# A change to a kernel

A Trainium2 kernel in raw Bass. Each change is traced through the code before it is run; then its result is given, and at the end why.

## The inputs

From the reference program:

~~~python
D_MODEL = 1024
BATCH = 1
SEQ = 128
DEPTH = 1
DEC_BATCH = 1
DEC_SEQ = 512
PAST_LEN = 128
GRID_W = 64
HEAD_DIM = 64
N_Q_HEADS = 8
N_KV_HEADS = 2
GQA_GROUP = N_Q_HEADS // N_KV_HEADS
D_ATTN = N_Q_HEADS * HEAD_DIM
D_KV = N_KV_HEADS * HEAD_DIM
RWKV_HEAD = 64
N_RWKV_HEADS = 8
D_RWKV = N_RWKV_HEADS * RWKV_HEAD
DECAY_LORA = 32
AAA_LORA = 32
GATE_LORA = 96
D_RWKV_IN = 3 * D_RWKV + 2 * DECAY_LORA + 2 * AAA_LORA + GATE_LORA
D_IN = D_ATTN + 2 * D_KV + D_RWKV_IN
D_MIX = D_ATTN + D_RWKV
RWKV_SPLITS = [D_RWKV, 2 * D_RWKV, 3 * D_RWKV, 3 * D_RWKV + 2 * DECAY_LORA, 3 * D_RWKV + 2 * DECAY_LORA + 2 * AAA_LORA]
N_GROUPS = 4
EXPERTS_PER_GROUP = 4
N_EXPERTS = N_GROUPS * EXPERTS_PER_GROUP
TOP_K_FINE = 2
D_EXPERT = 512
Q_BLOCK = 128
ROPE_THETA = 10000.0
NORM_EPS = 1e-6
GN_EPS = 64e-5
DECAY_SCALE = 0.6065306597
kernel_name = 'hymba_gqa_rwkv7_hmoe_diffusion_step'
~~~

The reference program's inputs, by name, type and shape:

~~~text
x_prompt: float32 [1, 128, 1024]
x_sample: float32 [1, 512, 1024]
cache_k: float32 [1, 1, 128, 2, 64]
cache_v: float32 [1, 1, 128, 2, 64]
state_rwkv: float32 [1, 1, 2, 8, 64, 64]
c: float32 [1, 1024]
c_ctx: float32 [1024]
w_mod: float32 [1, 1024, 6144]
b_mod: float32 [1, 6144]
norm1_g: float32 [1, 1024]
norm2_g: float32 [1, 1024]
w_in: float32 [1, 1024, 2528]
mu_shift: float32 [1, 2, 1760]
q_norm_g: float32 [1, 64]
k_norm_g: float32 [1, 64]
w0: float32 [1, 2, 512]
w_lora_up: float32 [1, 2, 32, 512]
a0: float32 [1, 2, 512]
a_lora_up: float32 [1, 2, 32, 512]
g_lora_up: float32 [1, 96, 512]
k_k: float32 [1, 512]
k_a: float32 [1, 512]
r_k: float32 [1, 8, 64]
ln_x_g: float32 [1, 512]
ln_x_b: float32 [1, 512]
w_out: float32 [1, 1024, 1024]
router_c: float32 [1, 1024, 4]
router_c_b: float32 [1, 4]
router_f: float32 [1, 1024, 16]
router_f_b: float32 [1, 16]
exp_gate: float32 [1, 16, 1024, 512]
exp_up: float32 [1, 16, 1024, 512]
exp_down: float32 [1, 16, 512, 1024]
~~~

## The kernel

This version passes the check below. Parts that the changes do not touch are left out, as marked.

~~~python
from contextlib import ExitStack
import numpy as np
import concourse.bass as bass
from concourse import mybir
F32 = mybir.dt.float32
I32 = mybir.dt.int32
ACT = mybir.ActivationFunctionType
ALU = mybir.AluOpType
AX = mybir.AxisListType
P = 128
D = 1024
KT = D // P
T_CTX, T_LAT = 128, 512
T = T_CTX + T_LAT
NTT = T // P
# ... lines 16 to 21 left out
D_RWKV = 512
NC4 = D_RWKV // P
# ... lines 24 to 26 left out
C = 64
NCH = T // C
DS = 0.6065306597
NG, EPG, NE = 4, 4, 16
FE = 512
QROWS = 32
CAPQ = (4, 3, 5, 2, 2, 4, 2, 2, 4, 3, 3, 3, 3, 4, 2, 2)
FIXED = (1, 0)
RANK_OF = (14, 15, 0, 8, 9, 1, 10, 11, 2, 4, 5, 6, 7, 3, 12, 13)
NR = sum(CAPQ) // 4
NOV = 12
SPARE_ROW = NE * T
EPS = 1e-6
GN_EPS = 64e-5
GRID_W = 64
BIG = 3.0e38
_CONST = {}
def _const_cols():
    at = 0
    for name, n in (("ident", P), ("sel", 2 * P), ("istack", C), ("upto", 2 * P), ("blockones", P),
                    ("spare", P), ("eye32", 32), ("eye16", 256),
                    ("rope_c", 4 * HD), ("rope_s", 4 * HD), ("nsel", 40), ("bsel", NTT * P),
                    ("ones", P), ("stricttri", P), ("prio", 4), ("tile_iota", NE), ("expert_row", NE),
                    ("tie", NE), ("rank_of", NE), ("cap_rows", NE), ("out_row", NE), ("gain_rows", 1)):
# ... lines 51 to 61 stand in the diff
    q = np.arange(P)
    half, pos = q // C, q % C
    put("ident", np.eye(P))
    put("istack", pos[:, None] == np.arange(C)[None])
# ... lines 66 to 71 left out
    s, t = pos[:, None], np.arange(C)[None]
    later = np.stack([(t > s), (t < s)], 1).astype(np.float32)
    incl = np.stack([(t >= s), (t <= s)], 1).astype(np.float32)
    cross = (s // 32 != t // 32).astype(np.float32)[:, None]
# ... lines 76 to 81 stand in the diff
    inv = (10000.0 ** (-np.arange(0, hh, 2, dtype=np.float32) / hh)).astype(np.float32)
    tok = np.arange(T_LAT)
    rc = np.zeros((T_LAT, HD), np.float32)
    rs = np.zeros((T_LAT, HD), np.float32)
# ... lines 86 to 108 left out
class Chain:
    def __init__(self, eng, sem):
        self.eng, self.sem, self.n = eng, sem, 0
    def __call__(self, ins):
        self.n += 1
        ins.then_inc(self.sem, 1)
        self.eng.wait_ge(self.sem, self.n)
def build(nc, x_prompt, x_sample, cache_k, cache_v, state_rwkv, c, c_ctx, w_mod, b_mod, norm1_g, norm2_g, w_in,
# ... lines 117 to 120 left out
    with ctx:
        phase_sems = []
        def sem(name):
            one = nc.alloc_semaphore(name)
            phase_sems.append(one)
            return one
        top = [0]
        arena = ctx.enter_context(nc.sbuf_tensor("arena", [P, 53000], F32))
        ps = ctx.enter_context(nc.psum_tensor("ps", [P, 8, 512], F32))
        def view(at, *shape):
            n = int(np.prod(shape))
            assert at + n <= 53000, (at, n)
            v = arena[:, at:at + n]
            if len(shape) == 1:
                return v
            names = "abcdef"[:len(shape)]
            return v.rearrange("p (%s) -> p %s" % (" ".join(names), " ".join(names)), **dict(zip(names, shape)))
# ... lines 138 to 149 left out
        ident, istack, ones, blockones = cst("ident"), cst("istack"), cst("ones"), cst("blockones")
        stricttri = cst("stricttri")
        eye32 = cst("eye32")
        mask_s = view(_CONST["bsel"][0], 2, 2, 2 * C)
# ... lines 154 to 161 left out
        LORA_AT = top[0]
# ... lines 163 to 171 left out
        wsel = take(2, NTT)
        slot_f = take(2, NTT)
        COND_AT = top[0]
        cond32 = take(KT, 35)
        vcache = take(P)
        back_i = ctx.enter_context(nc.sbuf_tensor("back_i", [P, 2 * NTT], I32))
# ... lines 178 to 180 left out
        CB = top[0]
        rws = view(CB, NET, T)
        qk = view(CB + NET * T, NTT, D_ATTN + D_KV)
        vv = view(CB + NET * T + NTT * (D_ATTN + D_KV), NTT, D_KV)
        R = CB + NET * T + NTT * D_QKV
        attn_d = nc.dram_tensor("attn_scratch", (P, NC4 * T), F32, kind="Internal").ap()
        bonus_d = nc.dram_tensor("bonus_scratch", (P, NC4 * T), F32, kind="Internal").ap()
        xg_d = nc.dram_tensor("gathered_tokens", (SPARE_ROW + P, D), F32, kind="Internal").ap()
        yg_d = nc.dram_tensor("expert_outputs", ((NR + NOV) * P, D), F32, kind="Internal").ap()
        mod_d = nc.dram_tensor("mod_scratch", (2, 4 * D), F32, kind="Internal").ap()
        MIX_SUMS_END = R + 4 * T + T + PAST + 8 * NC4 * T + 2 * NTT * D_RWKV + 24 * P + T + 120
        at = R
        xs = view(at, NTT, D); at += NTT * D
        shift1 = view(at, 2, D); gain1 = view(at + 2 * D, 2, D); at += 4 * D
        ring = view(at, 3, KT, 512); at += 3 * KT * 512
        hT = view(at, KT, T); at += KT * T
# ... lines 197 to 204 left out
        z_set, z_done = sem("ztile_set"), nc.alloc_semaphore("zero_done")
        ZERO_BEHIND = {6: range(0, 7), 7: (7,), 8: (8,), 9: (9,), 10: (10,)}
        ZERO_LATE = range(11, NE)
        def zero_region(sp, e, ztile):
            sp.dma_start(xg_d[e * T:(e + 1) * T, :].rearrange("(p b) (h n) -> p (b h) n", p=P, n=512),
                         ztile.unsqueeze(1).to_broadcast([P, 2 * NTT, 512])).then_inc(z_done, 16)
# ... lines 211 to 222 left out
        def chunk_of(what):
            kind, j = what
# ... lines 225 to 251 left out
        at = max(at, MIX_SUMS_END)
# ... lines 253 to 264 left out
        sq = qn
# ... lines 266 to 302 left out
        with nc.Block() as block:
            @block.sync
            def _(sp):
                for n, (what, slot) in enumerate(order1):
                    src, w = chunk_of(what)
                    if held_by[what]:
                        kind, j = held_by[what]
# ... lines 310 to 339 left out
            def _(pool):
                pool.memset(cond32, 0.0).then_inc(cond_zero, 1)
                pool.memset(raw, 0.0).then_inc(raw_zero, 1)
                pool.memset(ztile, 0.0).then_inc(z_set, 1)
                pool.wait_ge(h_ok, 1)
                for dst, src in small:
                    pool.dma_start(dst, src, allow_slow_non_contiguous=True).then_inc(ld_small, 16)
                for z in range(2):
                    pool.dma_start(lora_w[64 * z:64 * z + 32, :], w_lora_up[0, z]).then_inc(ld_small, 16)
                    pool.dma_start(lora_w[64 * z + 32:64 * z + 33, :], w0[0, z].unsqueeze(0)).then_inc(ld_small, 16)
                    for g in range(2):
                        pool.dma_start(lora_a[64 * g + 32 * z:64 * g + 32 * z + 32, :], a_lora_up[0, z]).then_inc(ld_small, 16)
                for g in range(2):
                    for cc in range(2):
                        pool.dma_start(brow2[4 * cc:4 * cc + 4, g, :], b_mod[0, 2048 * (1 + g):2048 * (2 + g)].rearrange(
                            "(j n) -> j n", n=512)).then_inc(ld_brow[g], 16)
                pool.wait_ge(h_ok, NTT)
                pool.memset(g2row[0:8, :], 1.0).then_inc(g2_ones, 1)
                pool.wait_ge(g2_ones, 1)
                for cc in range(2):
                    pool.dma_start(g2row[4 * cc:4 * cc + 2, :], norm2_g[0].rearrange("(j n) -> j n", n=512)).then_inc(ld_g2, 16)
# ... lines 361 to 585 left out
            def _(pe):
# ... lines 587 to 599 left out
                def h_turn(tt):
                    pe.wait_ge(h_ok, tt + 1)
                    if tt >= 2:
                        pe.wait_ge(hT_ok, tt - 1)
                    b = 2 * (tt % 2)
                    for k in range(KT):
                        mm = pe.transpose(ps[:, b + k // 4, (k % 4) * P:(k % 4 + 1) * P], htmp[:, tt % 2, k * P:(k + 1) * P], ident)
                    mm.then_inc(hT_mm, 1)
# ... lines 608 to 701 left out
        at = CHM + 8 * NC4 * T
# ... lines 703 to 708 left out
        zrow = view(53000 - 512, 512)
# ... lines 710 to 791 left out
        EARLY = 11
        first_mm, first_out, ld_mask = sem("first_diag_mm"), sem("first_diag_ok"), sem("ld_mask")
        ROUND = ((0, 1, 2), (3, 4))
        PV = 6
        with nc.Block() as block:
            @block.sync
            def _(sp):
                sp.wait_ge(z_again, 1)
                for e in ZERO_LATE:
                    zero_region(sp, e, zrow)
                sp.dma_start(xg_d[SPARE_ROW:, :].rearrange("p (h n) -> p h n", n=512), zrow.unsqueeze(1).to_broadcast([P, 2, 512])).then_inc(z_done, 16)
                sp.dma_start(yg_d[NR * P:, :].rearrange("(p b) (h n) -> p (b h) n", p=P, n=512),
                             zrow.unsqueeze(1).to_broadcast([P, 2 * NOV, 512])).then_inc(z_done, 16)
                sp.wait_ge(z_done, 16 * (NE + 2))
            @block.gpsimd
            def _(pool):
                for u in range(2):
# ... lines 809 to 815 stand in the diff
                def bonus_sums(c4):
                    pe.wait_ge(rk_ok, c4 + 1)
                    if c4:
# ... lines 819 to 945 left out
            def _(act):
# ... lines 947 to 954 left out
                def key_factors(c4):
                    act.wait_ge(siga_ok, 2 * c4 + 2)
                    for z in range(2):
                        act.activation(part(z, K_, c4), part(z, B_, c4), ACT.Identity, bias=ka1v[:, c4:c4 + 1],
                                       scale=kav[:, c4:c4 + 1]).then_inc(kf_ok, 1)
                def exps(n, p):
# ... lines 961 to 964 left out
                    last = C - 1 if z == 0 else 0
# ... lines 966 to 1138 left out
            def _(pool):
                nc.clear_and_free_semaphores(phase_sems)
# ... lines 1141 to 1224 left out
        with nc.Block() as block:
# ... lines 1226 to 1255 left out
            def _(pool):
                for s in range(STEPS):
                    if s >= 2:
                        pool.wait_ge(y_mm, s - 1)
                    u = UV[s % 2]
                    if s:
                        pool.wait_ge(u_zero, 2 * s)
                    for w in range(2):
                        for jh in range(2):
                            c_ = chunk_at(w ^ jh, s)
                            heads = rows(vt, c_ % 2)[:, c_ // 2].rearrange("q p j n -> q (p j) n")
                            pool.tensor_copy(rows(u, 1 - w)[:, w, jh::2], heads[:, jh::2]).then_inc(ld_v[s % 2], 1)
                            pool.wait_ge(ld_v[s % 2], 4 * (s // 2) + 2 * w + jh + 1)
                    for w in range(2):
                        if s or w:
                            pool.wait_ge(u_zero, 2 * s + w)
                        pool.memset(rows(u, w)[:, w], 0.0).then_inc(u_zero, 1)
                    if s == 0:
                        pool.wait_ge(u_zero, 2)
                        pool.memset(states[0], 0.0).then_inc(zeroed, 1)
                        pool.wait_ge(zeroed, 1)
            @block.tensor
            def _(pe):
# ... lines 1279 to 1289 left out
                def inner(s):
# ... lines 1291 to 1294 left out
                    for p in range(2):
                        for j in range(NC4):
                            h = p * NC4 + j
                            for z in range(2):
                                X = (T1 if z == 0 else T2)[g % 2]
# ... lines 1300 to 1583 left out
        XS = 53000 - NTT * D
        xs2 = view(XS, NTT, D)
        gate2 = view(XS - 2 * D, 2, D)
        RING, PIECE = XS - 2 * D - 9 * KT * FE, KT * FE
# ... lines 1588 to 1591 left out
        wg = [view(RING + j * PIECE, KT, FE) for j in (1, 7, 5)]
        wu = [view(RING + j * PIECE, KT, FE) for j in (2, 3, 6)]
        wd = [view(RING + j * PIECE, 4, D) for j in (8, 4, 0)]
        assert CB + HALF + 4 * D <= RING + PIECE and CB + 2 * HALF <= RING + PIECE and RING + 3 * PIECE <= CHM
        assert CHM + 2 * KT * 512 <= RING + 6 * PIECE and CHM + (NCH + 4) * CHUNK + HALF <= RING + 8 * PIECE
        ld_g, ld_u, ld_d = ([sem(f"{n}_{u}") for u in range(3)] for n in ("ld_gate_w", "ld_up_w", "ld_down_w"))
        ld_xg, y_st = [sem("ld_xg_0"), sem("ld_xg_1")], sem("y_stored")
# ... lines 1599 to 1608 left out
        xg = [view(P, D), view(CB + D, D)]
        SEGS = [[] for _ in range(NR)]
        FIRST_ROUND, LAST_ROUND = [], []
# ... lines 1612 to 1628 left out
        def small_view(*shape):
            v = view(lv[0], *shape)
            lv[0] += int(np.prod(shape))
            assert lv[0] <= LORA_AT + 4 * D_RWKV
            return v
        gmean, gvar = small_view(NCH * NC4), small_view(NCH * NC4)
        logits = small_view(NTT, NG + NE)
        mxc, m2c, gsum, m1f, m2f, e2 = (small_view(NTT) for _ in range(6))
# ... lines 1637 to 1645 left out
        sq, sq2 = small_view(NE, NE), small_view(NE, NE)
        plan_f, over_f = small_view(2, NE), small_view(1 + 2 * NOV)
        back_f, limit_f = small_view(2, NTT), small_view(2, NTT)
# ... lines 1649 to 1661 left out
        with nc.Block() as block:
# ... lines 1663 to 1685 left out
            def _(pool):
                for b, (t0, t1) in enumerate(BATCHES):
                    pool.wait_ge(slot_ok, b + 1)
                    for tt in range(t0, t1):
                        for r in range(2):
                            pool.indirect_dma_start(
                                out=xg_d, out_offset=bass.IndirectOffsetOnAxis(ap=slot_i[:, r * NTT + tt:r * NTT + tt + 1], axis=0),
                                in_=h2[tt], in_offset=None).then_inc(scattered[b], 16)
# ... lines 1694 to 1755 left out
            def _(pe):
# ... lines 1757 to 1802 left out
                def route_logits(tt):
                    cc = 0 if tt == 0 else 1
# ... lines 1805 to 1860 left out
            def _(dve):
# ... lines 1862 to 1893 left out
                def routing_weights():
                    dve.wait_ge(ld_cols, 64)
                    for cc in range(2):
                        ins = dve.tensor_tensor(shift_w[:, cc], router, mod_cols[:, 1, cc].unsqueeze(2).to_broadcast([P, KT, NG + NE]), ALU.mult)
                    ins.then_inc(rw_ok, 1)
                    for cc in range(2):
                        ins = dve.tensor_tensor(route_w[:, cc], router, mod_cols[:, 0, cc].unsqueeze(2).to_broadcast([P, KT, NG + NE]), ALU.mult)
                    ins.then_inc(rw_ok, 1)
                def base_row():
                    dve.wait_ge(base_mm, 1)
                    both = ps[:, 1, 160:160 + 2 * KT * (NG + NE)].rearrange("p (c k n) -> p c n k", c=2, k=KT)
                    for cc in range(2):
                        ins = dve.tensor_reduce(base[:, cc], both[:, cc], AX.X, ALU.add)
                    ch(ins)
                    ch(dve.tensor_tensor(base, base, rbias.unsqueeze(1).to_broadcast([P, 2, NG + NE]), ALU.add))
                def residual(tt, halves=(0, 1)):
                    cc = 0 if tt == 0 else 1
# ... lines 1911 to 1914 left out
                    for half in halves:
                        cols = slice(512 * half, 512 * half + 512)
                        dve.wait_ge(mix_mm, 2 * tt + 1 + half)
                        ch(dve.tensor_tensor(h2[tt][:, cols], ps[:, b + half, :], gate1[:, cc, cols], ALU.mult))
                        ins = dve.tensor_tensor(xs2[:, tt, cols], xs2[:, tt, cols], h2[tt][:, cols], ALU.add)
                        if half or tt == NTT - 1:
                            ins.then_inc(x2_ok if half else x2a_ok, 1)
                def scale_of(tt):
# ... lines 1923 to 1927 left out
                    dve.tensor_scalar(ssq[:, tt:tt + 1], ssq[:, tt:tt + 1], 1.0 / D, EPS, ALU.mult, ALU.add).then_inc(v2_ok, 1)
# ... lines 1929 to 1933 left out
                def normed(tt):
                    cc = 0 if tt == 0 else 1
                    ch(dve.scalar_tensor_tensor(h2[tt], xs2[:, tt, :], rstd[:, tt:tt + 1], gain2[:, cc, :], ALU.mult, ALU.mult))
                    dve.tensor_tensor(h2[tt], h2[tt], shift2[:, cc, :], ALU.add).then_inc(h2_ok, 1)
# ... lines 1938 to 1944 left out
                def choose(b, t0, t1):
                    n, ts = t1 - t0, slice(t0, t1)
                    dve.wait_ge(lg_mm, t1)
                    for tt in range(t0, t1):
                        ins = dve.scalar_tensor_tensor(logits[:, tt], ps[:, (0, 0, 1, 1, 0)[tt], tt * 32:tt * 32 + NG + NE], rstd[:, tt:tt + 1],
# ... lines 1950 to 1961 left out
                    dve.tensor_tensor(e2[:, ts], m2f[:, ts], m1f[:, ts], ALU.subtract).then_inc(d2_ok, 1)
                    for r, hot in ((0, hot1), (1, hot2)):
                        ins = dve.tensor_tensor(E12[:, r, ts].rearrange("p t (g e) -> p t g e", g=NG),
# ... lines 1965 to 1967 left out
                def place_rows(b, t0, t1):
                    n, ts = t1 - t0, slice(t0, t1)
                    dve.wait_ge(rank_mm, b + 1)
                    at, bank = rank_at(b), ps[:, 4 + b % 2]
# ... lines 1972 to 2035 left out
        yo, hid, xgT, sg, hidT = view(CB, D), view(CB + 2 * D, FE), view(P + D, KT, P), view(P + 2 * D, FE), view(LORA_AT + 4 * D_RWKV, 4, P)
        assert CB + 2 * D + FE <= RING and P + 2 * D + FE <= _CONST["prio"][0] and lv[0] <= LORA_AT + 4 * D_RWKV
        (xgT_mm, xgT_ok, g6_mm, u6_mm, sg_ok, hsg_ok, hid_ok, hT6_mm, hT6_ok, y6_mm, yo_a, yo_v) = (sem(n) for n in (
# ... lines 2039 to 2049 stand in the diff
            w = 64 if SEGS[r][0][3] == 2 else 32
            return [(QROWS * c, w, n) for n, c0, _, nq in SEGS[r] for c in range(c0, c0 + nq, w // QROWS)]
        def n_over(eng):
            return eng.value_load(over_i[0:1, 0:1], min_val=0, max_val=NOV)
        with nc.Block() as block:
# ... lines 2055 to 2060 stand in the diff
                sp.dma_start(wd[2], down_of(e)).then_inc(ld_d[2], 16)
                order = sorted((3 * FIRST_ROUND[n] + (0, 1, 5)[k], n, k) for n in range(3, NE) for k in range(3))
                for _, n, k in order:
                    r = LAST_ROUND[n - 3]
                    e = expert_at(sp, n)
                    if k == 0:
                        sp.wait_ge(g6_mm, r + 1)
                        sp.dma_start(wg[n % 3], gate_of(e)).then_inc(ld_g[n % 3], 16)
                    elif k == 1:
                        sp.wait_ge(u6_mm, r + 1)
                        sp.dma_start(wu[n % 3], up_of(e)).then_inc(ld_u[n % 3], 16)
# ... lines 2072 to 2084 stand in the diff
                            sp.wait_ge(o_gm, j + 1)
                            sp.dma_start(wg[OSLOT], gate_of(e)).then_inc(o_gate, 16)
                            sp.wait_ge(o_um, j + 1)
# ... lines 2088 to 2093 stand in the diff
                    pe.wait_ge(ld_xg[r % 2], rows_landed(r))
                    for k in range(KT):
                        mm = pe.transpose(ps[:, XT0 + k // 4, (k % 4) * P:(k % 4 + 1) * P], xg[r % 2][:, k::KT], ident)
                    mm.then_inc(xgT_mm, 1)
                def gate_up(r):
                    pe.wait_ge(xgT_ok, r + 1)
                    for w, b, landed_, done in ((wg, GA, ld_g, g6_mm), (wu, UP, ld_u, u6_mm)):
# ... lines 2101 to 2103 left out
                        for k in range(KT):
                            for c, m, n in tiles_of(r):
                                mm = pe.matmul(ps[c:c + m, b, :], xgT[:, k, c:c + m], w[n % 3][:, k, :], start=(k == 0), stop=(k == KT - 1))
                        mm.then_inc(done, 1)
                def h_turn(r):
                    pe.wait_ge(hid_ok, r + 1)
# ... lines 2110 to 2115 stand in the diff
                            pe.wait_ge(ld_d[n % 3], 16 * (n // 3 + 1))
                    pe.wait_ge(hT6_ok, r + 1)
                    if r:
                        pe.wait_ge(yo_a, r)
                        pe.wait_ge(yo_v, r)
                    for half in range(2):
                        for k in range(4):
                            for c, m, n in tiles_of(r):
                                mm = pe.matmul(ps[c:c + m, Y0 + half, :], hidT[:, k, c:c + m], wd[n % 3][:, k, half * 512:(half + 1) * 512],
                                               start=(k == 0), stop=(k == 3))
                    mm.then_inc(y6_mm, 1)
                x_turn(0)
                gate_up(0)
                x_turn(1)
                h_turn(0)
                for r in range(1, NR):
# ... lines 2132 to 2149 stand in the diff
                            mm.then_inc(o_xt, 1)
                            pe.wait_ge(o_xo, j + 1)
                            pe.wait_ge(o_gate, j * 16 + 16)
                            for k in range(KT):
                                mm = pe.matmul(ps[:, GA, :], xgT[:, k, :], wg[OSLOT][:, k, :], start=(k == 0), stop=(k == KT - 1))
                            mm.then_inc(o_gm, 1)
                            pe.wait_ge(o_up, j * 16 + 16)
                            for k in range(KT):
                                mm = pe.matmul(ps[:, UP, :], xgT[:, k, :], wu[OSLOT][:, k, :], start=(k == 0), stop=(k == KT - 1))
                            mm.then_inc(o_um, 1)
                            pe.wait_ge(o_hid, j + 1)
                            for k in range(4):
                                mm = pe.transpose(ps[:, HT, k * P:(k + 1) * P], hid[:, k::4], ident)
                            mm.then_inc(o_ht, 1)
                            pe.wait_ge(o_ho, j + 1)
                            pe.wait_ge(o_down, j * 16 + 16)
                            for half in range(2):
                                for k in range(4):
# ... lines 2168 to 2173 stand in the diff
                    act.wait_ge(g6_mm, r + 1)
                    act.activation(sg, ps[:, GA, :], ACT.Sigmoid).then_inc(sg_ok, 1)
# ... lines 2176 to 2184 stand in the diff
                        act.wait_ge(y_st, 16 * r)
                    act.activation(yo[:, 0:512], ps[:, Y0, :], ACT.Copy).then_inc(yo_a, 1)
                    act.wait_ge(yo_a, r + 1)
                    act.wait_ge(yo_v, r + 1)
                    act.dma_start(yg_d[r * P:(r + 1) * P, :], yo).then_inc(y_st, 16)
# ... lines 2190 to 2195 left out
                for r in range(1, NR):
                    sigmoid(r)
                    if r + 1 < NR:
# ... lines 2199 to 2211 stand in the diff
                            act.dma_start(xg[0], xg_d[bass.ds(row, P), :]).then_inc(o_rows, 16)
                            act.wait_ge(o_xt, j + 1)
                            act.activation(xgT, ps[:, XT0:XT0 + 2, :].rearrange("p b (k t) -> p (b k) t", t=P), ACT.Copy).then_inc(o_xo, 1)
                            act.wait_ge(o_gm, j + 2)
                            act.activation(sg, ps[:, GA, :], ACT.Sigmoid).then_inc(o_sg, 1)
                            act.wait_ge(o_ht, j + 1)
# ... lines 2218 to 2227 stand in the diff
                ch = Chain(dve, dve6)
                def wide(v, n):
                    return v.unsqueeze(1).to_broadcast([P, n, v.shape[1]])
# ... lines 2231 to 2236 left out
                def overflow_table():
                    iota = cst("tile_iota")
# ... lines 2239 to 2253 left out
                def overflow_rows(hot):
                    iota = cst("tile_iota")
# ... lines 2256 to 2268 left out
                def result_rows():
# ... lines 2270 to 2275 left out
                    ch(dve.tensor_tensor(limit_f, slot_f, limit_f, ALU.is_ge))
                    lookup(back_f, ovsum)
                    ch(dve.tensor_tensor(limit_f, limit_f, back_f, ALU.mult))
# ... lines 2279 to 2285 stand in the diff
                    ch(dve.tensor_scalar(m1f[:, ts], e2[:, ts], 1.0, None, ALU.add))
# ... lines 2287 to 2292 stand in the diff
                    dve.wait_ge(hsg_ok, r + 1)
                    dve.wait_ge(u6_mm, r + 1)
                    dve.tensor_tensor(hid, sg, ps[:, UP, :], ALU.mult).then_inc(hid_ok, 1)
                def y_out(r):
                    dve.wait_ge(y6_mm, r + 1)
                    if r:
                        dve.wait_ge(y_st, 16 * r)
                    dve.tensor_copy(yo[:, 512:], ps[:, Y0 + 1, :]).then_inc(yo_v, 1)
                hidden(0)
                hot = overflow_table()
                for r in range(1, NR):
                    hidden(r)
                    if r == 1:
                        overflow_rows(hot)
# ... lines 2307 to 2314 stand in the diff
                    with dve.Fori(0, NOV) as j:
                        with dve.If(j < more):
                            dve.wait_ge(o_sg, j + 1)
                            dve.tensor_tensor(sg, sg, ps[:, GA, :], ALU.mult).then_inc(o_hs, 1)
                            dve.wait_ge(o_hs, j + 1)
                            dve.wait_ge(o_um, j + 2)
# ... lines 2321 to 2359 stand in the diff
        'exp_gate', 'exp_up', 'exp_down']
_OUTS = [((1, T_CTX, D), 'float32'), ((1, T_LAT, D), 'float32'), ((1, 1, T_CTX, NKV, HD), 'float32'),
         ((1, 1, T_CTX, NKV, HD), 'float32'), ((1, 1, 2, 8, HD, HD), 'float32')]
# ... lines 2363 to 2379 left out
~~~

## The check

Each version is built for the chip and then run in the instruction-level simulator with its race detector on. The run must end, and the outputs must be finite and agree with the reference within bounds. A version can fail by a data race, a semaphore race, a deadlock, NaN or inf, wrong values, a read of memory that it has not written, or a refusal by the build. The simulator fills memory that was never written with NaN and refuses most reads of bytes that still belong to an earlier tile.

## Change 1, to the kernel above

~~~diff
--- before.py
+++ after.py
@@ -51,11 +51,12 @@
         _CONST[name] = (at, n)
         at += n
     _CONST["mask_s"] = (at, 8 * C)
+    _CONST["row_iota"] = (at + 8 * C, P)
     return at
 NCONST = _const_cols()
 EARLY_CONST = 3 * P
 def const_table():
-    out = np.zeros((P, NCONST + 8 * C), np.float32)
+    out = np.zeros((P, NCONST + 8 * C + P), np.float32)
     def put(name, value):
         a, n = _CONST[name]
         out[:, a:a + n] = np.asarray(value, np.float32).reshape(P, n)
@@ -76,6 +77,7 @@
     near = ((s // 32 == t // 32) & (s // 16 != t // 16)).astype(np.float32)[:, None]
     own = (half[:, None, None] == (np.arange(2)[:, None] ^ np.arange(2)[None])[None])[:, :, :, None, None]
     put("mask_s", np.where(own, np.stack([later * (cross - near), incl], 2)[:, :, None], np.stack([later, incl], 2)[:, :, None]))
+    put("row_iota", np.broadcast_to(q, (P, P)))
     put("eye32", (q % 32)[:, None] == np.arange(32)[None])
     put("eye16", np.broadcast_to(np.eye(16).reshape(1, 256), (P, 256)))
     hh = HD // 2
@@ -809,7 +811,7 @@
                     pool.wait_ge(st_row[u], 32)
                 pool.memset(zrow, 0.0).then_inc(z_again, 1)
                 pool.wait_ge(kkb_mm, NC4)
-                pool.dma_start(mask_s.rearrange("p z a n -> p (z a n)"), consts[:, NCONST:]).then_inc(ld_mask, 16)
+                pool.dma_start(mask_s.rearrange("p z a n -> p (z a n)"), consts[:, NCONST:NCONST + 8 * C]).then_inc(ld_mask, 16)
                 pool.wait_ge(ld_mask, 16)
             @block.tensor
             def _(pe):
@@ -2039,11 +2041,47 @@
             "xgT_mm", "xgT_ok", "gate_mm", "up_mm", "sig6_ok", "gsig_ok", "hid_ok", "hidT_mm", "hidT_ok", "down_mm",
             "yo_act", "yo_dve"))
         over_ok, dve6 = sem("over_ok"), sem("dve6")
-        (o_rows, o_gate, o_up, o_down, o_xt, o_xo, o_gm, o_um, o_sg, o_hs, o_hid, o_ht, o_ho, o_ym, o_ya, o_yv, o_st) = (sem(n) for n in (
+        (o_rows, o_gate, o_up, o_down, o_xt, o_xo, o_gm, o_um, o_sg, o_hs, o_hid, o_ht, o_ho, o_ym, o_ya, o_yv) = (sem(n) for n in (
             "o_rows", "o_gate_w", "o_up_w", "o_down_w", "o_turned", "o_turn_ok", "o_gate_mm", "o_up_mm", "o_sig", "o_gsig", "o_hid",
-            "o_hid_mm", "o_hidT", "o_down_mm", "o_y_act", "o_y_dve", "o_stored"))
+            "o_hid_mm", "o_hidT", "o_down_mm", "o_y_act", "o_y_dve"))
         GA, UP, XT0, HT, Y0 = 0, 1, 2, 4, 5
-        OSLOT = NE % 3
+        OSLOT = 2
+        EARLY = NR - 2
+        assert LAST_ROUND[NE - 3] == EARLY and NE % 3 == 1 and not EARLY % 2
+        iota = view(LORA_AT - P, P)
+        early_ok, ld_iota, m7_ok, dg_ok, oh_mm, oh_ok, late_mm, yl_ok, yc_ok, f_mm, y7, st7 = (sem(n) for n in (
+            "early_rows_ok", "ld_iota", "weights_by_row", "diagonals_ok", "weights_turned", "weights_by_slot", "late_down_mm",
+            "late_gated", "late_plain", "final_mm", "y7", "st7"))
+        got = [sem(f"gathered_{tt}") for tt in range(NTT)]
+        o_m, o_mt, o_oh, o_fm, o_acc, o_dv, o_end = (sem(n) for n in (
+            "o_by_row", "o_turned_w", "o_by_slot", "o_final_mm", "o_added", "o_dve", "o_end"))
+        row_parts = [wg[1].rearrange("p k n -> p (k n)")[:, D * i:D * (i + 1)] for i in range(4)]
+        row_parts += [wu[1].rearrange("p k n -> p (k n)")[:, D * i:D * (i + 1)] for i in range(4)]
+        yA, yB = row_parts[0:NTT], row_parts[NTT:] + [xg[1], yo]
+        flat0 = wg[0].rearrange("p k n -> p (k n)")
+        y_gated, y_plain = ([flat0[:, D * (2 * i + a):D * (2 * i + a + 1)] for i in range(2)] for a in range(2))
+        hidT_last = wu[0].rearrange("p k n -> p (k n)")[:, 0:512].rearrange("p (k t) -> p k t", t=P)
+        by_row = [sq.rearrange("p a b -> p (a b)")[:, 0:P], sq.rearrange("p a b -> p (a b)")[:, P:],
+                  sq2.rearrange("p a b -> p (a b)")[:, 0:P], sq2.rearrange("p a b -> p (a b)")[:, P:]]
+        one_choice = view(CB + 2 * D + FE, P)
+        slot_a, slot_b = view(LORA_AT + 5 * D_RWKV, 2, P), xg[0].rearrange("p (c t) -> p c t", t=P)
+        assert CB + 2 * D + FE + P <= RING and KT * (NG + NE) + NG + NE + 2 * NTT + 2 * NC4 * NCH >= 2 * P
+        diag_at = view(COND_AT, 3, P)
+        last_diag = small_view(P)
+        rel = small_view(3, 2, NTT)
+        PLAIN = (0, NTT - 1)
+        DIAG = {(0, 0): diag_at[:, 0], (0, 1): diag_at[:, 1], (NTT - 1, 0): diag_at[:, 2], (NTT - 1, 1): last_diag}
+        ORDER7 = (1, 2, 3, 0, 4)
+        BANKS7 = {1: slice(0, 2), 2: slice(4, 8, 3), 3: slice(5, 7), 0: slice(2, 4), 4: slice(0, 2)}
+        YB = (Y0, XT0)
+        BATCH_IN, BATCHES7 = {3: 0, 9: 1, 10: 2}, ((8, 9), (0, 1, 2, 3), (4, 5, 6, 7))
+        def by_slot(i, tt):
+            n = i * NTT + tt
+            return slot_b[:, n] if n < 8 else slot_a[:, n - 8]
+        o_by_slot, o_by_row = flat0[:, 0:NTT * P].rearrange("p (t s) -> p t s", s=P), flat0[:, D:D + NTT * P].rearrange("p (t s) -> p t s", s=P)
+        o_scaled = flat0[:, 2 * D:3 * D]
+        def halves7(v):
+            return v.rearrange("p (h n) -> p h n", h=2)
         def tiles_of(r):
             if len(SEGS[r]) == 1:
                 return [(0, P, SEGS[r][0][0])]
@@ -2055,6 +2093,7 @@
             @block.sync
             def _(sp):
                 e = expert_at(sp, 2)
+                sp.dma_start(iota, consts[:, NCONST + 8 * C:]).then_inc(ld_iota, 16)
                 sp.dma_start(wg[2], gate_of(e)).then_inc(ld_g[2], 16)
                 sp.dma_start(wu[2], up_of(e)).then_inc(ld_u[2], 16)
                 sp.dma_start(wd[1], exp_down[0, FIXED[1]].rearrange("(p k) n -> p k n", p=P)).then_inc(ld_d[1], 16)
@@ -2072,13 +2111,17 @@
                     else:
                         sp.wait_ge(y6_mm, r + 1)
                         sp.dma_start(wd[n % 3], down_of(e)).then_inc(ld_d[n % 3], 16)
+                def store(tt):
+                    dst = y_prompt[0] if tt == 0 else y_sample[0, (tt - 1) * P:tt * P, :]
+                    sp.dma_start(dst, yA[tt]).then_inc(st7, 16)
+                for n, tt in enumerate(ORDER7):
+                    sp.wait_ge(y7, n + 1)
+                    store(tt)
                 sp.wait_ge(over_ok, 1)
                 more = n_over(sp)
                 with sp.If(more > 0):
-                    held = LAST_ROUND[NE - 3]
-                    sp.wait_ge(g6_mm, held + 1)
-                    sp.wait_ge(u6_mm, held + 1)
-                    sp.wait_ge(y6_mm, held + 1)
+                    sp.wait_ge(late_mm, 4)
+                    sp.wait_ge(st7, 16 * NTT)
                     with sp.Fori(0, NOV) as j:
                         with sp.If(j < more):
                             e = sp.value_load(over_i[0:1, bass.ds(j + 1, 1)], min_val=0, max_val=NE - 1)
@@ -2088,6 +2131,20 @@
                             sp.dma_start(wu[OSLOT], up_of(e)).then_inc(o_up, 16)
                             sp.wait_ge(o_ym, j + 1)
                             sp.dma_start(wd[OSLOT], down_of(e)).then_inc(o_down, 16)
+                    sp.wait_ge(o_end, 1)
+                    for tt in range(NTT):
+                        store(tt)
+                    sp.wait_ge(st7, 32 * NTT)
+                sp.wait_ge(st7, 16 * NTT)
+            @block.gpsimd
+            def _(pool):
+                pool.wait_ge(early_ok, 1)
+                pool.wait_ge(y_st, 16 * EARLY)
+                for tt in ORDER7:
+                    for r, dst in enumerate((yA, yB)):
+                        pool.indirect_dma_start(
+                            out=dst[tt], out_offset=None, in_=yg_d,
+                            in_offset=bass.IndirectOffsetOnAxis(ap=back_i[:, r * NTT + tt:r * NTT + tt + 1], axis=0)).then_inc(got[tt], 16)
             @block.tensor
             def _(pe):
                 def x_turn(r):
@@ -2110,6 +2167,31 @@
                     for k in range(4):
                         mm = pe.transpose(ps[:, HT, k * P:(k + 1) * P], hid[:, k::4], ident)
                     mm.then_inc(hT6_mm, 1)
+                def oh_turn(b):
+                    pe.wait_ge(m7_ok, b + 1)
+                    if b:
+                        pe.wait_ge(oh_ok, b)
+                    for a, n in enumerate(BATCHES7[b]):
+                        mm = pe.transpose(ps[:, 7, a * P:(a + 1) * P], by_row[a], ident)
+                    mm.then_inc(oh_mm, 1)
+                def late_half(r, half):
+                    turned_, bank = (hidT, Y0) if r == EARLY else (hidT_last, XT0)
+                    for k in range(4):
+                        for c, m, n in tiles_of(r):
+                            mm = pe.matmul(ps[c:c + m, bank + half, :], turned_[:, k, c:c + m], wd[n % 3][:, k, half * 512:(half + 1) * 512],
+                                           start=(k == 0), stop=(k == 3))
+                    mm.then_inc(late_mm, 1)
+                def late_rows(tt, i, first, last):
+                    src = (y_plain if tt in PLAIN else y_gated)[i]
+                    for half in range(2):
+                        mm = pe.matmul(ps[:, BANKS7[tt], :][:, half], by_slot(i, tt), src[:, 512 * half:512 * half + 512], start=first, stop=last)
+                    if last:
+                        mm.then_inc(f_mm, 1)
+                def early_rows(tt):
+                    pe.wait_ge(got[tt], 32)
+                    for r, rows_ in enumerate((yA, yB)):
+                        for half in range(2):
+                            pe.matmul(ps[:, BANKS7[tt], :][:, half], DIAG[tt, r], rows_[tt][:, 512 * half:512 * half + 512], start=(r == 0), stop=False)
                 def down(r):
                     for n, _, q0, _ in SEGS[r]:
                         if q0 == 0:
@@ -2132,18 +2214,49 @@
                     gate_up(r)
                     if r + 1 < NR:
                         x_turn(r + 1)
-                    down(r - 1)
-                    h_turn(r)
-                down(NR - 1)
+                    if r <= EARLY:
+                        down(r - 1)
+                        h_turn(r)
+                    if r in BATCH_IN:
+                        oh_turn(BATCH_IN[r])
+                pe.wait_ge(ld_d[(NE - 3) % 3], 16 * ((NE - 3) // 3 + 1))
+                pe.wait_ge(hT6_ok, EARLY + 1)
+                pe.wait_ge(yo_a, EARLY)
+                pe.wait_ge(yo_v, EARLY)
+                late_half(EARLY, 0)
+                h_turn(NR - 1)
+                late_half(EARLY, 1)
+                for n in (NE - 2, NE - 1):
+                    pe.wait_ge(ld_d[n % 3], 16 * (n // 3 + 1))
+                pe.wait_ge(hT6_ok, NR)
+                late_half(NR - 1, 0)
+                late_half(NR - 1, 1)
+                pe.wait_ge(oh_ok, 3)
+                pe.wait_ge(dg_ok, 1)
+                pe.wait_ge(yl_ok, 2)
+                late_rows(1, 0, True, False)
+                late_rows(2, 0, True, False)
+                pe.wait_ge(yc_ok, 2)
+                late_rows(3, 0, True, False)
+                pe.wait_ge(yl_ok, 4)
+                for tt in (1, 2, 3):
+                    late_rows(tt, 1, False, True)
+                pe.wait_ge(yc_ok, 4)
+                for tt in PLAIN:
+                    if tt:
+                        pe.wait_ge(y7, 1)
+                    early_rows(tt)
+                    late_rows(tt, 0, False, False)
+                    late_rows(tt, 1, False, True)
                 pe.wait_ge(over_ok, 1)
                 more = n_over(pe)
                 with pe.If(more > 0):
-                    for one in (o_gm, o_um, o_ym):
+                    for one in (o_gm, o_um, o_ym, o_acc):
                         pe.nop().then_inc(one, 1)
-                    pe.wait_ge(yo_a, NR)
-                    pe.wait_ge(yo_v, NR)
+                    pe.wait_ge(y7, NTT)
                     with pe.Fori(0, NOV) as j:
                         with pe.If(j < more):
+                            pe.wait_ge(o_acc, j * NTT + 1)
                             pe.wait_ge(o_rows, j * 16 + 16)
                             for k in range(KT):
                                 mm = pe.transpose(ps[:, XT0 + k // 4, (k % 4) * P:(k % 4 + 1) * P], xg[0][:, k::KT], ident)
@@ -2168,6 +2281,20 @@
                                     mm = pe.matmul(ps[:, Y0 + half, :], hidT[:, k, :], wd[OSLOT][:, k, half * 512:(half + 1) * 512],
                                                    start=(k == 0), stop=(k == 3))
                             mm.then_inc(o_ym, 1)
+                            pe.wait_ge(o_m, j + 1)
+                            for tt in range(NTT):
+                                mm = pe.transpose(ps[:, XT0 + tt // 4, (tt % 4) * P:(tt % 4 + 1) * P], o_by_row[:, tt], ident)
+                            mm.then_inc(o_mt, 1)
+                            pe.wait_ge(o_oh, j + 1)
+                            pe.wait_ge(o_ya, j + 1)
+                            pe.wait_ge(o_yv, j + 1)
+                            for tt in range(NTT):
+                                if tt >= 2:
+                                    pe.wait_ge(o_acc, j * NTT + tt)
+                                for half in range(2):
+                                    mm = pe.matmul(ps[:, (GA, Y0)[tt % 2] + half, :], o_by_slot[:, tt], yo[:, 512 * half:512 * half + 512],
+                                                   start=True, stop=True)
+                                mm.then_inc(o_fm, 1)
             @block.scalar
             def _(act):
                 def sigmoid(r):
@@ -2176,9 +2303,17 @@
                 def x_out(r):
                     act.wait_ge(xgT_mm, r + 1)
                     act.activation(xgT, ps[:, XT0:XT0 + 2, :].rearrange("p b (k t) -> p (b k) t", t=P), ACT.Copy).then_inc(xgT_ok, 1)
+                def oh_out(b):
+                    act.wait_ge(oh_mm, b + 1)
+                    dst = (slot_a, slot_b[:, 0:4], slot_b[:, 4:8])[b]
+                    act.activation(dst, ps[:, 7, 0:P * len(BATCHES7[b])].rearrange("p (c t) -> p c t", t=P), ACT.Copy).then_inc(oh_ok, 1)
+                def y_late(i):
+                    for half in range(2):
+                        act.wait_ge(late_mm, 2 * i + half + 1)
+                        act.activation(y_plain[i][:, 512 * half:512 * half + 512], ps[:, YB[i] + half, :], ACT.Copy).then_inc(yc_ok, 1)
                 def h_out(r):
                     act.wait_ge(hT6_mm, r + 1)
-                    act.activation(hidT, ps[:, HT, :].rearrange("p (k t) -> p k t", t=P), ACT.Copy).then_inc(hT6_ok, 1)
+                    act.activation(hidT if r < NR - 1 else hidT_last, ps[:, HT, :].rearrange("p (k t) -> p k t", t=P), ACT.Copy).then_inc(hT6_ok, 1)
                 def y_out(r):
                     act.wait_ge(y6_mm, r + 1)
                     if r:
@@ -2199,13 +2334,17 @@
                         x_out(r + 1)
                     if r + 3 < NR:
                         load_rows(act, r + 3)
-                    y_out(r - 1)
+                    if r <= EARLY:
+                        y_out(r - 1)
                     h_out(r)
-                y_out(NR - 1)
-                act.wait_ge(y_st, 16 * NR)
+                    if r in BATCH_IN:
+                        oh_out(BATCH_IN[r])
+                y_late(0)
+                y_late(1)
                 act.wait_ge(over_ok, 1)
                 more = n_over(act)
                 with act.If(more > 0):
+                    act.wait_ge(y7, NTT)
                     with act.Fori(0, NOV) as j:
                         with act.If(j < more):
                             row = act.value_load(over_i[0:1, bass.ds(j + 1 + NOV, 1)], min_val=0, max_val=SPARE_ROW)
@@ -2218,10 +2357,9 @@
                             act.activation(hidT, ps[:, HT, :].rearrange("p (k t) -> p k t", t=P), ACT.Copy).then_inc(o_ho, 1)
                             act.wait_ge(o_ym, j + 2)
                             act.activation(yo[:, 0:512], ps[:, Y0, :], ACT.Copy).then_inc(o_ya, 1)
-                            act.wait_ge(o_ya, j + 1)
-                            act.wait_ge(o_yv, j + 1)
-                            act.dma_start(yg_d[bass.ds(j * P + NR * P, P), :], yo).then_inc(o_st, 16)
-                            act.wait_ge(o_st, j * 16 + 16)
+                            act.wait_ge(o_mt, j + 1)
+                            act.activation(o_by_slot, ps[:, XT0:XT0 + 2, :].rearrange("p b (c t) -> p (b c) t", t=P)[:, 0:NTT], ACT.Copy).then_inc(o_oh, 1)
+                            act.wait_ge(o_acc, j * NTT + NTT + 1)
                             act.activation(sg[:, 0:1], sg[:, 0:1], ACT.Copy)
             @block.vector
             def _(dve):
@@ -2279,7 +2417,12 @@
                     lookup(back_f, outE)
                     ch(dve.tensor_tensor(back_f, back_f, limit_f, ALU.add))
                     ch(dve.tensor_tensor(back_f, back_f, slot_f, ALU.add))
-                    ch(dve.tensor_copy(back_i[:, :], back_f.rearrange("p r t -> p (r t)")))
+                    ch(dve.tensor_scalar(limit_f, back_f, float(EARLY * P), float(2 * P), ALU.is_ge, ALU.mult))
+                    ch(dve.tensor_tensor(limit_f, limit_f, back_f, ALU.add))
+                    ch(dve.tensor_scalar(limit_f, limit_f, float((NR + NOV) * P - 1), None, ALU.min))
+                    dve.tensor_copy(back_i[:, :], limit_f.rearrange("p r t -> p (r t)")).then_inc(early_ok, 1)
+                    for i in range(3):
+                        ch(dve.tensor_scalar(rel[:, i], back_f, -float((EARLY + i) * P), None, ALU.add))
                 def weigh(t0, t1):
                     ts = slice(t0, t1)
                     ch(dve.tensor_reduce(gsum[:, ts], expc[:, ts], AX.X, ALU.add))
@@ -2287,6 +2430,39 @@
                     ch(dve.tensor_tensor(m1f[:, ts], m1f[:, ts], gsum[:, ts], ALU.mult))
                     ch(dve.reciprocal(wsel[:, 0, ts], m1f[:, ts]))
                     ch(dve.tensor_tensor(wsel[:, 1, ts], wsel[:, 0, ts], e2[:, ts], ALU.mult))
+                def weight_of(step, to, i, tt):
+                    step(dve.scalar_tensor_tensor(to, iota, rel[:, i, 0, tt:tt + 1], wsel[:, 0, tt:tt + 1].to_broadcast([P, P]), ALU.is_equal, ALU.mult))
+                    step(dve.scalar_tensor_tensor(one_choice, iota, rel[:, i, 1, tt:tt + 1], wsel[:, 1, tt:tt + 1].to_broadcast([P, P]), ALU.is_equal, ALU.mult))
+                    return dve.tensor_tensor(to, to, one_choice, ALU.add)
+                def weights_by_row(b):
+                    dve.wait_ge(ld_iota, 16)
+                    if b:
+                        dve.wait_ge(oh_mm, b)
+                    for a, n in enumerate(BATCHES7[b]):
+                        ch(weight_of(ch, by_row[a], n // NTT, n % NTT))
+                    dve.tensor_copy(one_choice[:, 0:1], by_row[0][:, 0:1]).then_inc(m7_ok, 1)
+                def diagonals():
+                    for (tt, r), to in DIAG.items():
+                        ch(dve.tensor_scalar(to, ident, wsel[:, r, tt:tt + 1], None, ALU.mult))
+                    dve.tensor_copy(one_choice[:, 0:1], ident[:, 0:1]).then_inc(dg_ok, 1)
+                def gated(i):
+                    for half in range(2):
+                        cols = slice(512 * half, 512 * half + 512)
+                        dve.wait_ge(late_mm, 2 * i + half + 1)
+                        dve.tensor_tensor(y_gated[i][:, cols], gate2[:, 1, cols], ps[:, YB[i] + half, :], ALU.mult).then_inc(yl_ok, 1)
+                def early_sum(tt):
+                    dve.wait_ge(got[tt], 32)
+                    ch(dve.scalar_tensor_tensor(yA[tt], yB[tt], e2[:, tt:tt + 1], yA[tt], ALU.mult, ALU.add))
+                    ch(dve.scalar_tensor_tensor(yA[tt], yA[tt], wsel[:, 0, tt:tt + 1], gate2[:, 1], ALU.mult, ALU.mult))
+                    ch(dve.tensor_tensor(yA[tt], yA[tt], xs2[:, tt, :], ALU.add))
+                def final(n, tt):
+                    dve.wait_ge(f_mm, n + 1)
+                    both_ = ps[:, BANKS7[tt], :]
+                    if tt in PLAIN:
+                        ch(dve.tensor_tensor(halves7(yA[tt]), halves7(gate2[:, 0 if tt == 0 else 1]), both_, ALU.mult))
+                        dve.tensor_tensor(yA[tt], yA[tt], xs2[:, tt, :], ALU.add).then_inc(y7, 1)
+                    else:
+                        dve.tensor_tensor(halves7(yA[tt]), halves7(yA[tt]), both_, ALU.add).then_inc(y7, 1)
                 def hidden(r):
                     dve.wait_ge(sg_ok, r + 1)
                     dve.tensor_tensor(sg, sg, ps[:, GA, :], ALU.mult).then_inc(hsg_ok, 1)
@@ -2307,8 +2483,19 @@
                     if r == 2:
                         result_rows()
                         weigh(0, NTT)
-                    y_out(r - 1)
-                y_out(NR - 1)
+                    if r == 4:
+                        diagonals()
+                    if r in BATCH_IN:
+                        weights_by_row(BATCH_IN[r])
+                    if r <= EARLY:
+                        y_out(r - 1)
+                early_sum(1)
+                early_sum(2)
+                gated(0)
+                early_sum(3)
+                gated(1)
+                for n, tt in enumerate(ORDER7):
+                    final(n, tt)
                 dve.wait_ge(over_ok, 1)
                 more = n_over(dve)
                 with dve.If(more > 0):
@@ -2321,39 +2508,22 @@
                             dve.tensor_tensor(hid, sg, ps[:, UP, :], ALU.mult).then_inc(o_hid, 1)
                             dve.wait_ge(o_ym, j + 2)
                             dve.tensor_copy(yo[:, 512:], ps[:, Y0 + 1, :]).then_inc(o_yv, 1)
-        yA, yB = view(CB, NTT, D), view(CB + NTT * D, NTT, D)
-        got, y7, st7, dve7 = [sem(f"gathered_{tt}") for tt in range(NTT)], sem("y7"), sem("st7"), sem("dve7")
-        first7 = sem("first7")
-        with nc.Block() as block:
-            @block.gpsimd
-            def _(pool):
-                for tt in range(NTT):
-                    for r, dst in enumerate((yA, yB)):
-                        pool.indirect_dma_start(
-                            out=dst[:, tt, :], out_offset=None, in_=yg_d,
-                            in_offset=bass.IndirectOffsetOnAxis(ap=back_i[:, r * NTT + tt:r * NTT + tt + 1], axis=0)).then_inc(got[tt], 16)
-            @block.vector
-            def _(dve):
-                ch = Chain(dve, dve7)
-                for tt in range(NTT):
-                    cc = 0 if tt == 0 else 1
-                    dve.wait_ge(got[tt], 32)
-                    dve.wait_ge(first7, tt + 1)
-                    ch(dve.scalar_tensor_tensor(yA[:, tt, :], yB[:, tt, :], wsel[:, 1, tt:tt + 1], yA[:, tt, :], ALU.mult, ALU.add))
-                    ch(dve.tensor_tensor(yA[:, tt, :], yA[:, tt, :], gate2[:, cc, :], ALU.mult))
-                    dve.tensor_tensor(yA[:, tt, :], yA[:, tt, :], xs2[:, tt, :], ALU.add).then_inc(y7, 1)
-            @block.scalar
-            def _(act):
-                for tt in range(NTT):
-                    act.wait_ge(got[tt], 32)
-                    act.activation(yA[:, tt, :], yA[:, tt, :], ACT.Copy, scale=wsel[:, 0, tt:tt + 1]).then_inc(first7, 1)
-            @block.sync
-            def _(sp):
-                for tt in range(NTT):
-                    sp.wait_ge(y7, tt + 1)
-                    dst = y_prompt[0] if tt == 0 else y_sample[0, (tt - 1) * P:tt * P, :]
-                    sp.dma_start(dst, yA[:, tt, :]).then_inc(st7, 16)
-                sp.wait_ge(st7, 16 * NTT)
+                            done = [0]
+                            def step(ins):
+                                done[0] += 1
+                                ins.then_inc(o_dv, 1)
+                                dve.wait_ge(o_dv, j * (4 * NTT + 1) + done[0])
+                            for tt in range(NTT):
+                                step(weight_of(step, o_by_row[:, tt], 2, tt))
+                            step(dve.tensor_scalar(rel[:, 2], rel[:, 2], -float(P), None, ALU.add))
+                            dve.tensor_copy(one_choice[:, 0:1], o_by_row[:, 0, 0:1]).then_inc(o_m, 1)
+                            for tt in range(NTT):
+                                cc = 0 if tt == 0 else 1
+                                dve.wait_ge(o_acc, j * NTT + tt + 1)
+                                dve.wait_ge(o_fm, j * NTT + tt + 1)
+                                step(dve.tensor_tensor(halves7(o_scaled), halves7(gate2[:, cc]), ps[:, (GA, Y0)[tt % 2]:(GA, Y0)[tt % 2] + 2, :], ALU.mult))
+                                dve.tensor_tensor(yA[tt], yA[tt], o_scaled, ALU.add).then_inc(o_acc, 1)
+                    dve.tensor_copy(one_choice[:, 0:1], ident[:, 0:1]).then_inc(o_end, 1)
 _INS = ['x_prompt', 'x_sample', 'cache_k', 'cache_v', 'state_rwkv', 'c', 'c_ctx', 'w_mod', 'b_mod', 'norm1_g',
         'norm2_g', 'w_in', 'mu_shift', 'q_norm_g', 'k_norm_g', 'w0', 'w_lora_up', 'a0', 'a_lora_up', 'g_lora_up',
         'k_k', 'k_a', 'r_k', 'ln_x_g', 'ln_x_b', 'w_out', 'router_c', 'router_c_b', 'router_f', 'router_f_b',
~~~

### Trace

1. Hunks in order.
- `row_iota` is added behind `mask_s` in the constant table, and the mask load is bounded to `8 * C` columns.
- `o_st` goes. `OSLOT` becomes 2 and `EARLY = NR - 2`. There are new semaphores, and aliases over `wg[1]`, `wu[1]`, `wg[0]`, `wu[0]`, `xg[0]`, `xg[1]`, `yo`, `sq`, `sq2`, the cond/vcache area, `LORA_AT - P` and `LORA_AT + 5 * D_RWKV`.
- sync: iota load, final stores, overflow waits and second stores.
- gpsimd: gathers move into this block.
- tensor: weight transposes in bank 7, `late_half`, `early_rows`, `late_rows`, overflow combine.
- scalar: `oh_out`, `y_late`, `hidT_last`, overflow changes.
- vector: clamped `back_i`, `rel`, weights, diagonals, sums, finals, overflow accumulation. The old last block is removed.

2. Rounds. `CAPQ` sums to 48, so NR = 12 and EARLY = 10. Cumulative quarters are 4, 7, 12, 14, 16, 20, 22, 24, 28, 31, 34, 37, 40, 44, 46, 48. If packed in this order, expert 13 fills round 10 (slot 1), and 14 and 15 share round 11 (slots 2 and 0). The assert `LAST_ROUND[NE - 3] == EARLY` agrees.

3. Do remaining waits on `y6_mm` starve, as `down` now stops at 9 and the count at 10? Weight loads wait for `LAST_ROUND[n - 3] + 1`: n = 13 needs 9, n = 14 and n = 15 need 10. `y_out` reaches 9 and needs 10. The late `ld_d` waits are 80, 80 and 96, matching 5, 5 and 6 loads. Nothing needs 11.

4. The gathers overwrite `wg[1]` and `wu[1]`, which `gate_up(10)` reads. Pool waits `y_st >= 160`, ten stores of 16. Store 9 follows `y_out(9)`, which waits `y6_mm >= 10`. PE issues `gate_up(10)`, `x_turn(11)`, `down(9)`, and the TensorE page says matmuls complete in program order. So `wg[1]`, `wu[1]` and `xg[1]` (round 11's rows) are finished. `yo` is released by its own store, since all 160 increments are in. Ten pieces of 1024 are needed: eight ring parts plus `xg[1]` and `yo`.

5. Gather indices. Rows below 1280 stay. Late rows 1280..1535 become 1536..1791, and overflow rows rise and are clamped to 3071. Those rows are zeroed at `yg_d[NR * P:, :]` under `z_done`, and nothing stores there now. So each choice counts once: early by gather, late by `rel`. `early_ok` is on the final `back_i` copy, ahead of Pool.

6. Weights. `by_row` holds (iota == rel) * weight for both choices. `sq` and `sq2` are reused from r = 3, after `result_rows` at r = 2. Batch 0 sends n = 8, 9 to `slot_a`; batches 1 and 2 send 0..7 to `slot_b`, and `by_slot` decodes the same. `slot_b` is `xg[0]`, last read by `x_turn(10)` at PE r = 9, before `oh_turn(1)`; `oh_out(1)` waits `oh_mm >= 2`. Batch b overwrites `by_row` after `oh_mm >= b`, and bank 7 is reused after `oh_ok >= b`. At r = 10 DVE waits `oh_mm >= 2`, supplied by PE at r = 9, so no cycle forms.

7. Who reads the aliased small areas? `diag_at` needs 384 of the 408 elements of `cond32` and `vcache`. `slot_a` needs 256, and its assert totals 160 + 20 + 10 + 80 = 270. The owners of `LORA_AT - P`, and of the lines ahead of `wsel`, are left out. `small_view` has its own assert.

8. PSUM at the tail. `late_half(10, ·)` takes banks 5 and 6 after `yo_a` and `yo_v` reach 10. `h_turn(11)` takes bank 4 after `hT6_ok >= 11`. `late_half(11, ·)` takes banks 2 and 3, copied out before `gate_up(11)` through `xgT_ok`. Token tile 1 takes 0, 1 after `hid_ok` 12; tile 2 takes 4, 7 after `hT6_ok` 12 and `oh_ok` 3; tile 3 takes 5, 6 after `yl_ok` 2 and `yc_ok` 2; tile 0 takes 2, 3 after both reach 4; tile 4 reuses 0, 1 after `y7 >= 1`. Every token tile's group owns its banks while it is open, so the interleaved starts of `late_rows` clear no other tile's sum.

9. Do ScalarE and VectorE meet in one bank? `act.wait_ge(late_mm, 2 * i + half + 1)` and the same DVE wait in `gated` release both to read `ps[:, YB[i] + half, :]`. For i = 1 no order exists: banks 2 and 3 can be read by both at once. The PSUM page says this pair of reads raises `PSUM_COLLISION` on the chip. It is a real hardware hazard. Both accesses are reads, the values in the simulator are unaffected, and whether its detector reports read with read is not stated. This remains the largest risk.

10. SBUF at the tail. `y_gated` and `y_plain` fill `wg[0]` after `late_mm >= 1`, behind `gate_up(11)`. `hidT_last` lies in `wu[0]`, written after `hT6_mm` 12, also behind it. `hidT` for round 10 is not rewritten while `late_half(10, 1)` reads it.

11. Arithmetic. Gated tiles form (yA + e2 * yB) * w0 * gate + x, then add late rows already gated. `weigh` makes w1 = w0 * e2, so this matches. Plain tiles sum diagonals and late rows, then gate and add x. The finals follow `ORDER7` = 1, 2, 3, 0, 4, which is the `f_mm` order. `gated` has one PSUM input and one SBUF input, legal for VectorE.

12. Overflow. Slot 2's last readers are covered by `late_mm >= 4`. DVE steps per trip are 15 + 1 + 5 = 21 = 4 * NTT + 1. `o_acc` starts at 1 through PE's nop and gains 5 per trip: PE at j = 1 waits 6. Tile 2 waits j * 5 + 2, meaning tile 0 was added, so its bank pair is free; tile 4 waits for tile 2 likewise. DVE's first increment of `o_acc` follows its wait for the nop's. `yA` changes only after `o_fm`, which needs weights sync loads after `st7 >= 80`. The second stores wait `o_end`, then 160.

13. One-element marker copies into `one_choice` are unchained, but later writers come after a chained wait on a later DVE operation, and the one VectorE queue is FIFO.

14. Weighing. No certain fault follows from the printed lines. The riskiest new access for memory reuse is the gather into `wg[1]`, closed by `pool.wait_ge(y_st, 16 * EARLY)`. The open risks are the unordered ScalarE and VectorE reads of banks 2, 3, 5 and 6, and the unseen owner of `LORA_AT - P`. Forecast: the version should pass, with a bank conflict the likeliest alternative.

Verdict before the run: it passes the check (chance of passing: 66 in 100).

### Result

The version failed with a data race.

~~~text
PsumBankConflict: PSUM bank conflict (core 0): DVE READ(ps) and the earlier Activation READ(ps) both use PSUM bank 5, partitions 0-31, and nothing orders them: the earlier instruction is Activation instruction #471 and engine DVE is only synchronized with Activation instructions through #469.
Prior Instruction I-8997 : ACT Activation wait:S[late_down_mm]>=1 out=[dt.float32@arena_set+14088:[[53000, 128], [1, 512]]] in=[dt.float32@ps_set+2560:[[4096, 128], [1, 512]], 0, 1, 0] func=ActivationFunctionType.Copy  update:S[late_plain]++1
Current Instruction I-9358 : DVE TensorTensor wait:S[late_down_mm]>=1 out=[dt.float32@arena_set+13064:[[53000, 128], [1, 512]]] in=[dt.float32@arena_set+46856:[[53000, 128], [1, 512]], dt.float32@ps_set+2560:[[4096, 128], [1, 512]]] op=AluOpType.mult  update:S[late_gated]++1
~~~

## Trying a fix

Step 9 found this fault. `y_late(0)` (I-8997) and `gated(0)` (I-9358) both wait only for `late_down_mm` >= 1, then read bank 5; DVE knows Activation through #469, not #471. The repair must order each pair of reads, banks 5, 6, 2 and 3 alike.

~~~diff
--- before.py
+++ after.py
@@ -2450,4 +2450,5 @@
                         cols = slice(512 * half, 512 * half + 512)
                         dve.wait_ge(late_mm, 2 * i + half + 1)
+                        dve.wait_ge(yc_ok, 2 * i + half + 1)
                         dve.tensor_tensor(y_gated[i][:, cols], gate2[:, 1, cols], ps[:, YB[i] + half, :], ALU.mult).then_inc(yl_ok, 1)
                 def early_sum(tt):
~~~

Each ScalarE copy raises `yc_ok` on completion, so the VectorE read of the same bank starts after it, for all four halves. The counts are 1 to 4 and ScalarE supplies four. `y_late` waits only for `late_mm`, so no cycle forms; later increments follow the counted ones on one engine. What remains is a fault the first one hid, such as the unseen owner of `LORA_AT - P` or the overflow branch; that weighs moderately. Chance of passing: 85 in 100.

The patched version passed the check.

The run confirms that the added `yc_ok` wait removes the reported conflict and that none shows for the other three halves; it was not run on a chip. The patch cures the fault. It gives up the overlap of the two reads of one half, while ScalarE may still copy the next half as VectorE multiplies the earlier one. The `late_mm` wait kept in `gated` is now implied by `yc_ok`.

## Why change 1 failed

The deciding rule is the Trainium skill's PSUM page: two engines must not be in one bank and quadrant at once, reads against reads included. In the starting kernel `y_out` gave ScalarE bank `Y0` and VectorE bank `Y0 + 1`, so those two copies never shared one.

The result can be wrong on a chip when the reads overlap: colliding reads mostly return wrong data.

The trace in hindsight. Step 9 found the fault and then discounted it: "the values in the simulator are unaffected, and whether its detector reports read with read is not stated." It left open that two reads might be excused, and the run does report them. Two identical waits on `late_mm` with one shared slice were enough to forecast a failure.

The reported pair is the one for i = 0, whose banks step 14 lists among its open risks. Nothing orders it, since the `early_sum` calls before `gated(0)` do not wait on `y_late`.

Step 14 then wrote "No certain fault follows". The missing order was certain from the printed lines; only the physical overlap depends on timing.

The second risk named, the owner of `LORA_AT - P`, did not come true in the check: the patched version leaves that view as it was and passes.

To carry over. When a change lets two engines access one PSUM bank and quadrant, at the same columns or at others, check that a wait, direct or through other engines, orders the two accesses. One matmul semaphore that releases both a ScalarE and a VectorE read does not order them, and they conflict even though neither engine writes.
